# Two-layer trunk: state-space mixer, differential attention and gated FFNs

A Trainium2 kernel in raw Bass, and a series of changes to it. Each change is traced through the code, then its result is given.

The kernel runs a state-space mixer and a gated FFN, then attention and a second FFN, over 512 tokens of width 1,024. Weights arrive as units: the sync queue loads `raw`, ScalarE writes the high part `w_hi`, GpSimd or Vector writes the remainder `w_lo`, and PE multiplies from two alternating slots. The semaphores `hi_made`, `lo_made` and `unit_done` count units through all eight phases, so a wait on a count stands for all units below it. In the mixer, each of eight groups reloads broadcast running sums into `acs_bc` and their exponentials into `ecs_bc`, builds decay weights in `m_t`, and forms y on PE. Vector orders its own dependent steps through the `Chain` object, and hardware loops cover all trips except those written out before or after them.

## The inputs

The reference program's inputs, by name, type and shape:

~~~text
x: float32 [1, 512, 1024]
ssm_w_in: float32 [1, 1024, 6176]
ssm_conv_w: float32 [1, 4, 4096]
ssm_conv_b: float32 [1, 4096]
ssm_dt_bias: float32 [1, 32]
ssm_A_log: float32 [1, 32]
ssm_D: float32 [1, 32]
ssm_norm_g: float32 [1, 2048]
ssm_w_out: float32 [1, 2048, 1024]
attn_w_qkv: float32 [1, 1024, 3072]
attn_lambda_q1: float32 [1, 64]
attn_lambda_k1: float32 [1, 64]
attn_lambda_q2: float32 [1, 64]
attn_lambda_k2: float32 [1, 64]
attn_subln_g: float32 [1, 128]
attn_w_out: float32 [1, 1024, 1024]
norm_mix_pre: float32 [2, 1024]
norm_mix_post: float32 [2, 1024]
norm_ffn_pre: float32 [2, 1024]
norm_ffn_post: float32 [2, 1024]
ffn_w_up: float32 [2, 1024, 5632]
ffn_conv_w: float32 [2, 3, 5632]
ffn_conv_b: float32 [2, 5632]
ffn_w_down: float32 [2, 2816, 1024]
~~~

## The kernel

This version passes the check below. Parts that the changes do not touch are left out, as marked.

~~~python
import math
from contextlib import ExitStack, contextmanager
import numpy as np
import concourse.bass as bass
from concourse import mybir
F32 = mybir.dt.float32
F32R = mybir.dt.float32r
ALU = mybir.AluOpType
ACT = mybir.ActivationFunctionType
AX = mybir.AxisListType
P = 128
S = 512
NB = S // P
D = 1024
KC = D // P
DI = 2 * D
YC = DI // P
NG, HG, HD = 8, 4, 64
HS = NG * HG
SSM_T, FFN_T = 4, 3
NH, DH = 8, 64
DFF = 2816
FC = DFF // P
HU = FC // 2
UW = HU * P
EPS = 1e-6
LAMBDA_INIT = 0.8 - 0.6 * math.exp(-0.3 * 1)
MASKED = -1e30
NORM0 = 0
SSM0 = NORM0 + 8 * KC
SSMW = 4 * (SSM_T + 1) + 4
FFN0 = SSM0 + NG * SSMW
FFNW = 2 * (FFN_T + 1)
SUBLN = FFN0 + 2 * FC * FFNW
DTB = SUBLN + 1
ALOG = DTB + 1
NPAR = ALOG + 1
# ... lines 38 to 56 left out
class Chain:
    def __init__(self, sem):
        self.sem, self.n, self.dyn = sem, 0, 0
    def __call__(self, ins):
        ins.then_inc(self.sem, 1)
        self.n += 1
    def value(self):
        return self.n + self.dyn
    @contextmanager
    def loop(self, i, start, trips, per):
        first = self.n
        self.dyn = (i - start) * per
        yield
        assert self.n - first == per, (self.n - first, per)
        self.dyn = 0
        self.n = first + per * trips
def trunk(nc, x_in, w_mix, w_sout, w_up0, w_dn0, w_qkv, w_aout, w_up1, w_dn1, params, lam_in, out):
    ctx = ExitStack()
    with ctx:
        MIX, SOUT, UP0, DN0, QKV, AOUT, UP1, DN1 = PH = phases()
        dram_of = dict(zip(PH, (w_mix, w_sout, w_up0, w_dn0, w_qkv, w_aout, w_up1, w_dn1)))
        def sb(name, shape, dt=F32, scope=ctx):
            return scope.enter_context(nc.sbuf_tensor(name, shape, dt))
        def sem(name):
            return ctx.enter_context(nc.semaphore(name))
# ... lines 82 to 109 left out
        with ExitStack() as ssm:
# ... lines 111 to 138 left out
            prev = sb("prev", [P, NB - 1, HG, HD], scope=ssm)
            pdec = sb("pdec", [P, HG, HD], scope=ssm)
            yt = sb("yt", [P, 2, S], scope=ssm)
            zs = sb("zs", [P, 2, S], scope=ssm)
            tri = sb("tri", [P, P], scope=ssm)
            dt_tok = sb("dt_tok", [P, NB, HS], scope=ssm)
            nacs = sb("nacs", [P, NB, HS], scope=ssm)
            acs_tok = sb("acs_tok", [P, NB, HS], scope=ssm)
            wdec = sb("wdec", [P, NB, HS], scope=ssm)
            acs_g = sb("acs_g", [P, NB, HG], scope=ssm)
        with ExitStack() as ffn:
            h_hi = sb("h_hi", [P, FC, S], F32R, scope=ffn)
            h_lo = sb("h_lo", [P, FC, S], F32R, scope=ffn)
            ug_f = sb("ug_f", [P, FFN_T - 1 + S], scope=ffn)
            cg = sb("cg", [P, S], scope=ffn)
            cu = sb("cu", [P, S], scope=ffn)
            sg = sb("sg", [P, S], scope=ffn)
            hb = sb("hb", [P, S], scope=ffn)
        with ExitStack() as att:
# ... lines 158 to 175 left out
        bank = [ctx.enter_context(nc.psum_tensor(f"bank{i}", [P, S], F32)) for i in range(2)]
        b_norm = ctx.enter_context(nc.psum_tensor("b_norm", [P, S], F32))
        b_x = ctx.enter_context(nc.psum_tensor("b_x", [P, 2, S], F32))
        b_cb = ctx.enter_context(nc.psum_tensor("b_cb", [P, S], F32))
        b_y = ctx.enter_context(nc.psum_tensor("b_y", [P, 2, S], F32))
        scores_in = (b_x, b_y)
        b_tr, b_pv = b_cb, b_norm
        scratch = nc.dram_tensor("scratch", [2, HS, S], F32).ap()
# ... lines 184 to 198 left out
        dtv_ready, dtv_back, dt_ready, dt_back = (
            sem("dtv_ready"), sem("dtv_back"), sem("dt_ready"), sem("dt_back"))
        dt_in, dt_exp, al_exp, acs_ready, ecs_ready = (
            sem("dt_in"), sem("dt_exp"), sem("al_exp"), sem("acs_ready"), sem("ecs_ready"))
        dtr_ready, tok_ready, tot_ready, dec_in, dec_exp = (
            sem("dtr_ready"), sem("tok_ready"), sem("tot_ready"), sem("dec_in"), sem("dec_exp"))
        silu_ready = sem("silu_ready")
        trb_ready, trx_ready, cb_ready, st_ready, y_ready = (
            sem("trb_ready"), sem("trx_ready"), sem("cb_ready"), sem("st_ready"), sem("y_ready"))
        btok_ready, skip_ready, col_ready, seg_ready, seg_exp = (
            sem("btok_ready"), sem("skip_ready"), sem("col_ready"), sem("seg_ready"), sem("seg_exp"))
        xw_ready, cbm_ready, prev_ready, m_ready, cs_ready = (
            sem("xw_ready"), sem("cbm_ready"), sem("prev_ready"), sem("m_ready"), sem("cs_ready"))
        y_gated, ysq_ready, ysq_added, y_normed = (
            sem("y_gated"), sem("ysq_ready"), sem("ysq_added"), sem("y_normed"))
        yhi_ready, ylo_ready = sem("yhi_ready"), sem("ylo_ready")
        table_in = sem("table_in")
        gate_ready, hb_ready, hhi_ready, hlo_ready = (
            sem("gate_ready"), sem("hb_ready"), sem("hhi_ready"), sem("hlo_ready"))
        s_ready, s_taken, mx_ready, p_ready, a_ready, tr_ready, tr_copied = (
# ... lines 219 to 224 left out
        N_CONST = 19
        MIX_CHAIN = 4 * (SSM_T - 1) + 10
        ATT_CHAIN = 2 * (4 * 3 + 4)
# ... lines 228 to 233 left out
        def gain(layer, kind, m):
            c = NORM0 + (layer * 4 + kind) * KC + m
            return par[:, c:c + 1]
        def col(c):
            return par[:, bass.ds(c, 1)]
        def slot_of(ph, j):
            return (ph.U0 + j) % 2
        def acc_of(ph, j):
            return bank[(ph.Q0 + j) % 2]
        def load_unit(sp, ph, j, rep):
            slot = slot_of(ph, rep)
            if not (isinstance(j, int) and ph.U0 + j < 2):
                sp.wait_ge(lo_made, ph.U0 + j - 1)
            sp.dma_start(raw[:, slot, 0:ph.width], dram_of[ph][j]).then_inc(raw_in[slot], 16)
        def split_hi(act, ph, j, rep):
            slot, U = slot_of(ph, rep), ph.U0 + j
# ... lines 250 to 252 left out
            nc.scalar.activation(w_hi[:, slot, 0:ph.width], raw[:, slot, 0:ph.width],
                                 ACT.Copy).then_inc(hi_made, 1)
        def split_lo(pool, ph, j, rep):
            slot = slot_of(ph, rep)
            pool.wait_ge(hi_made, ph.U0 + j + 1)
            nc.gpsimd.tensor_tensor(w_lo[:, slot, 0:ph.width], raw[:, slot, 0:ph.width],
                                    w_hi[:, slot, 0:ph.width].bitcast(F32), ALU.subtract).then_inc(lo_made, 1)
        def split_lo_dve(dve, ph, j, rep=None):
            slot = slot_of(ph, j if rep is None else rep)
            dve.wait_ge(hi_made, ph.U0 + j + 1)
            nc.vector.tensor_tensor(w_lo[:, slot, 0:ph.width], raw[:, slot, 0:ph.width],
                                    w_hi[:, slot, 0:ph.width].bitcast(F32), ALU.subtract).then_inc(lo_made, 1)
        def ahead(split, eng, ph, j, rep=None):
            if isinstance(j, int) and j >= ph.units:
                k = PH.index(ph) + 1
                if k < len(PH):
                    split(eng, PH[k], j - ph.units, j - ph.units)
            else:
                split(eng, ph, j, j if rep is None else rep)
        def wait_bank(pe, ph, j):
            if isinstance(j, int) and j < 2:
                if ph.prev is not None:
                    pv = ph.prev
                    pe.wait_ge(evac[pv.kind], pv.before[pv.kind] + pv.chunks - 1 + j)
            else:
                pe.wait_ge(evac[ph.kind], ph.before[ph.kind] + j - 1)
        def product(acc, slot, c, hi, lo, first, last):
            wh, wl = w_hi[:, slot, c * P:(c + 1) * P], w_lo[:, slot, c * P:(c + 1) * P]
# ... lines 281 to 283 left out
        def in_unit(pe, ph, j, rep):
            pe.wait_ge(lo_made, ph.U0 + j + 1)
            wait_bank(pe, ph, j)
            for c in range(KC):
# ... lines 288 to 295 left out
        def norm_root(act, n):
            act.wait_ge(stat_ready, n + 1)
            nc.scalar.activation(root[:], b_norm[:, 0:NB], ACT.Sqrt, bias=eps[:]).then_inc(root_ready, 1)
        def norm_diag(dve, n, split=False):
            def on_diagonal(dst, r):
                return nc.vector.tensor_tensor(dst[:], ident[:].unsqueeze(1).to_broadcast([P, NB, P]),
                                               r.unsqueeze(2).to_broadcast([P, NB, P]), ALU.mult)
# ... lines 303 to 327 left out
        def norm_before(n):
            return norm_no[[k for k in sum_no if sum_no[k] == n - 1][0]]
# ... lines 330 to 363 left out
        GAINS = {0: (None, (0, 0)), 1: ((0, 1), (0, 2)), 2: ((0, 3), (1, 0)), 3: ((1, 1), (1, 2)), 4: ((1, 3), None)}
        POOL_ADDS = {b: (1, 3, 5) for b in range(1, 4)}
# ... lines 366 to 371 left out
        def wait_x_scaled(eng, b):
            wait_x(eng, b, KC - 1)
# ... lines 374 to 413 left out
            def add(m):
                pool.wait_ge(scaled, sum(len(POOL_ADDS[k]) for k in range(1, b)) + POOL_ADDS[b].index(m) + 1)
                nc.gpsimd.tensor_tensor(x[:, m, :], x[:, m, :], mbuf[:, m, :], ALU.add).then_inc(x_new_pool, 1)
# ... lines 417 to 503 left out
            def split(eng, ph, j, rep):
                if not (ph is SOUT and isinstance(j, int) and j in (2, 3)):
                    split_hi(eng, ph, j, rep)
# ... lines 507 to 510 left out
        def out_phase_pool(pool, ph, body, b, nxt=None):
            out_phase(pool, ph, body, split_lo, lambda m, rep, u: add_square(pool, f"post{b}", m, rep))
            boundary_pool(pool, b, nxt)
        def conv(dve, ph, j, rep, ug, taps, wcol, dst, n_conv, mid=None):
            dve.wait_ge(unit_done, ph.U0 + j + 1)
            if not (isinstance(n_conv, int) and n_conv == 0):
                dve.wait_ge(conv_ready, n_conv)
            nc.vector.tensor_tensor(ug[:, taps - 1:taps - 1 + S], acc_of(ph, rep)[:], r_pre[:],
                                    ALU.mult).then_inc(evac["in"], 1)
            dve.wait_ge(evac["in"], ph.before["in"] + j + 1)
            ch(nc.vector.tensor_scalar(dst, ug[:, taps - 1:taps - 1 + S], col(wcol + taps - 1), col(wcol + taps),
                                       ALU.mult, ALU.add))
            if mid is not None:
                mid()
            for t in range(taps - 1):
                dve.wait_ge(dve_done, ch.value())
                ins = nc.vector.scalar_tensor_tensor(dst, ug[:, t:t + S], col(wcol + t), dst, ALU.mult, ALU.add)
                if t < taps - 2:
                    ch(ins)
            ins.then_inc(conv_ready, 1)
        def mix_y_pe(pe, g):
            pe.wait_ge(m_ready, g)
            pe.wait_ge(cs_ready, g)
            pe.wait_ge(prev_ready, g)
            for jj in range(2):
                for c in range(NB):
                    for half in range(2):
# ... lines 538 to 541 left out
                        if c:
                            last = nc.tensor.matmul(dst, prev[:, c - 1, hh, :],
                                                    cs_t[:, hh, (c - 1) * P:c * P], start=False, stop=True)
            last.then_inc(y_ready, 1)
        def mix_pe(pe, g, skip_x0=False, before=True):
            if not skip_x0:
                in_unit(pe, MIX, 1 + 6 * g, 1)
# ... lines 549 to 558 left out
            if before:
                pe.wait_ge(ysq_added, g)
                pe.wait_ge(btok_ready, g)
                norm_stat(yt[:, 0, :], 1)
            if skip_x0:
# ... lines 564 to 575 left out
            if skip_x0:
                pe.wait_ge(tok_ready, 1)
                nc.tensor.matmul(b_cb[:, 0:NB * HS], last_row[:], acs_tok[:].rearrange("p c h -> p (c h)"),
                                 start=True, stop=True).then_inc(tot_ready, 1)
            if before:
                norm_bcast(pe, norm_no["group"] + g - 1, split=True)
# ... lines 582 to 602 left out
                last = nc.tensor.transpose(b_norm[:, c * P:(c + 1) * P], bT[:, c * P:(c + 1) * P], ident[:])
            last.then_inc(trb_ready, 1)
            in_unit(pe, MIX, 6 + 6 * g, 6)
            pe.wait_ge(xw_ready, g + 1)
            pe.wait_ge(btok_ready, g + 1)
            for c in range(NB - 1):
                last = nc.tensor.matmul(b_x[:, c // 2, (c % 2) * 2 * P:(c % 2) * 2 * P + 2 * P], btok[:, c, :],
                                        xdd[:, c, :, :].rearrange("p h d -> p (h d)"), start=True, stop=True)
            last.then_inc(st_ready, 1)
        def segments(act, g, first=False):
            act.wait_ge(col_ready, g + 1)
            act.wait_ge(acs_in, 16 * g + 16)
            if not first:
                act.wait_ge(y_ready, g)
            for hh in range(HG):
                for c in range(NB):
                    ins = nc.scalar.activation(m_t[:, hh, c * P:(c + 1) * P], acs_bc[:, hh, c * P:(c + 1) * P],
                                               ACT.Relu, bias=acs_g[:, c, hh:hh + 1], scale=-1.0)
            ins.then_inc(seg_ready, 1)
        def mix_act(act, g, first=False, proj=True, before=True, mid=None):
            def silu(dst, src):
                nc.scalar.activation(dst, src, ACT.Silu).then_inc(silu_ready, 1)
            if proj:
                ahead(split_hi, act, MIX, 3 + 6 * g, 3)
                act.wait_ge(conv_ready, 4 * g + 1)
                if before:
                    act.wait_ge(trx_ready, g)
                silu(xc[:, 0, :], cv_s[:])
                if first:
                    act.wait_ge(dt_in, 1)
                    nc.scalar.activation(t_e[:], t_w[:], ACT.Exp).then_inc(dt_exp, 1)
                    nc.scalar.activation(d_ea[:], par[0:HS, ALOG:ALOG + 1], ACT.Exp).then_inc(al_exp, 1)
                ahead(split_hi, act, MIX, 4 + 6 * g, 4)
            if before:
# ... lines 637 to 639 left out
            if proj:
                act.wait_ge(conv_ready, 4 * g + 2)
                silu(xc[:, 1, :], cv_s[:])
                if first:
                    act.wait_ge(acs_ready, 1)
                    nc.scalar.activation(d_z[:], d_acs[:], ACT.Exp).then_inc(ecs_ready, 1)
            if proj:
                ahead(split_hi, act, MIX, 5 + 6 * g, 5)
            if mid is not None:
                mid(0)
            if before:
                norm_root(act, norm_no["group"] + g - 1)
            if mid is not None:
                mid(1)
            if not proj:
                return
            if not first:
                segments(act, g)
            act.wait_ge(conv_ready, 4 * g + 3)
            if before:
                act.wait_ge(cb_ready, g)
            silu(bT[:], cv_s[:])
            ahead(split_hi, act, MIX, 6 + 6 * g, 6)
            act.wait_ge(conv_ready, 4 * g + 4)
            if before:
                act.wait_ge(cs_ready, g)
            silu(cT[:], cv_s[:])
            act.wait_ge(silu_ready, 6 * g + 2)
            for jj in range(2):
                nc.scalar.activation(yt[:, jj, :], xc[:, jj, :], ACT.Copy,
                                     scale=col(SSM0 + SSMW * g + 4 * (SSM_T + 1) + jj)).then_inc(skip_ready, 1)
            ahead(split_hi, act, MIX, 7 + 6 * g, 7)
            act.wait_ge(evac["in"], 6 * g + 6)
            silu(zs[:, 0, :], zs[:, 0, :])
            if first:
                act.wait_ge(dec_in, 1)
                nc.scalar.activation(wdec[:], wdec[:], ACT.Exp).then_inc(dec_exp, 1)
            act.wait_ge(trb_ready, g + 1)
            if before:
                act.wait_ge(st_ready, g)
            nc.scalar.activation(btok[:].rearrange("p c n -> p (c n)"), b_norm[:], ACT.Copy).then_inc(btok_ready, 1)
            if first:
                segments(act, g, True)
            act.wait_ge(seg_ready, g + 1)
            nc.scalar.activation(m_t[:], m_t[:], ACT.Exp, scale=-1.0).then_inc(seg_exp, 1)
            ahead(split_hi, act, MIX, 8 + 6 * g, 8)
            act.wait_ge(evac["in"], 6 * g + 7)
            silu(zs[:, 1, :], zs[:, 1, :])
        def add_y_squares(pool, g):
            pool.wait_ge(ysq_ready, 2 * g)
            nc.gpsimd.tensor_tensor(yt[:, 0, :], yt[:, 0, :], yt[:, 1, :], ALU.add).then_inc(ysq_added, 1)
        def mix_pool(pool, g, first=False):
            for c in range(6):
                if c == 0 and not first:
                    add_y_squares(pool, g)
                if c == 4:
                    pool.wait_ge(silu_ready, 6 * g + 4)
                    pool.wait_ge(ecs_in, 16 * g + 16)
                    if not first:
                        pool.wait_ge(y_ready, g)
                    nc.gpsimd.tensor_tensor(cs_t[:], cT[:, P:S].unsqueeze(1).to_broadcast([P, HG, S - P]),
                                            ecs_bc[:, :, P:S], ALU.mult).then_inc(cs_ready, 1)
        def y_at(k):
            return ybuf[:, k, :]
        def mix_conv(dve, g, c, first):
            if not (first and c == 0):
                dve.wait_ge(silu_ready, 6 * g + c if c else 6 * g - 2)
            conv(dve, MIX, 1 + 6 * g + c, 1 + c, ug_s, SSM_T, SSM0 + SSMW * g + (SSM_T + 1) * c, cv_s[:], 4 * g + c,
                 mid=lambda: ahead(split_lo_dve, dve, MIX, 3 + 6 * g + c, 3 + c))
        def y_gate_dve(dve, g):
            dve.wait_ge(y_ready, g)
            dve.wait_ge(skip_ready, 2 * g)
            dve.wait_ge(silu_ready, 6 * g)
            for jj in range(2):
# ... lines 714 to 717 left out
        def y_norm_dve(dve, g):
            dve.wait_ge(bc_ready, norm_no["group"] + g)
            dve.wait_ge(y_gated, 2 * g)
            dve.wait_ge(ysq_ready, 2 * g)
            for jj in range(2):
                nc.vector.scalar_tensor_tensor(
                    y_at(2 * g - 2 + jj), y_at(2 * g - 2 + jj),
                    col(SSM0 + SSMW * (g - 1) + 4 * (SSM_T + 1) + 2 + jj), b_norm[:],
                    ALU.mult, ALU.mult).then_inc(y_normed, 1)
        def dt_dve(dve):
            def step(ins):
                ch(ins)
                dve.wait_ge(dve_done, ch.value())
            dve.wait_ge(dtv_back, 1)
            step(nc.vector.tensor_copy(t_v[:], b_cb[:, 0:NB * HS]))
            nc.vector.scalar_tensor_tensor(t_w[:], t_v[:], -1.0, t_v[:], ALU.mult, ALU.min).then_inc(dt_in, 1)
            dve.wait_ge(dt_exp, 1)
            step(nc.vector.tensor_scalar(t_p[:], t_e[:], 2.0, None, ALU.add))
            step(nc.vector.reciprocal(t_p[:], t_p[:]))
            step(nc.vector.tensor_tensor(t_z[:], t_e[:], t_p[:], ALU.mult))
            step(nc.vector.tensor_tensor(t_w[:], t_z[:], t_z[:], ALU.mult))
            step(nc.vector.tensor_scalar(t_p[:], t_w[:], 1.0 / 15, None, ALU.mult))
            for k in (13, 11, 9, 7, 5, 3):
                step(nc.vector.scalar_tensor_tensor(t_p[:], t_p[:], 1.0 / k, t_w[:], ALU.add, ALU.mult))
            step(nc.vector.scalar_tensor_tensor(t_p[:], t_p[:], 1.0, t_z[:], ALU.add, ALU.mult))
            step(nc.vector.tensor_scalar(t_v[:], t_v[:], 0.0, None, ALU.max))
            nc.vector.scalar_tensor_tensor(dt_tok[:].rearrange("p c h -> p (c h)"), t_p[:], 2.0, t_v[:],
                                           ALU.mult, ALU.add).then_inc(dt_ready, 1)
        def acs_dve(dve):
            dve.wait_ge(al_exp, 1)
            dve.wait_ge(dt_back, 1)
            ch(nc.vector.tensor_scalar(d_e[:], b_cb[0:HS, :], d_ea[:], -1.0, ALU.mult, ALU.mult))
            dve.wait_ge(dve_done, ch.value())
            for c in range(NB):
                ins = nc.vector.tensor_tensor_scan(d_acs[:, c * P:(c + 1) * P], ones[0:HS, :],
                                                   d_e[:, c * P:(c + 1) * P], 0.0, ALU.mult, ALU.add)
            ins.then_inc(acs_ready, 1)
        def mix_dve(dve, g, first=False, proj=True, before=True, mid=None):
            if proj:
                if not first:
                    dve.wait_ge(seg_ready, g)
                    nc.vector.tensor_copy(acs_g[:], acs_tok[:, :, bass.ds(HG * g, HG)]).then_inc(col_ready, 1)
                mix_conv(dve, g, 0, first)
                if first:
                    dt_dve(dve)
            if before:
                y_gate_dve(dve, g)
            if proj:
                mix_conv(dve, g, 1, first)
                if first:
                    acs_dve(dve)
# ... lines 769 to 781 left out
            if proj:
# ... lines 783 to 785 left out
                if first:
                    dve.wait_ge(tot_ready, 1)
                    dve.wait_ge(dve_done, ch.value())
                    nc.vector.tensor_tensor(wdec[:].rearrange("p c h -> p (c h)"), b_cb[:, 0:NB * HS],
                                            nacs[:].rearrange("p c h -> p (c h)"), ALU.add).then_inc(dec_in, 1)
            if before:
                y_norm_dve(dve, g)
            if not proj:
                return
            if first:
                nc.vector.tensor_copy(acs_g[:], acs_tok[:, :, 0:HG]).then_inc(col_ready, 1)
            if first:
                dve.wait_ge(dec_exp, 1)
                ch(nc.vector.tensor_tensor(wdec[:], wdec[:], dt_tok[:], ALU.mult))
                dve.wait_ge(dve_done, ch.value())
            dve.wait_ge(trx_ready, g + 1)
            if not first:
                dve.wait_ge(st_ready, g)
            for wgt, dst in ((dt_tok, xdt), (wdec, xdd)):
                for half in range(2):
                    ins = nc.vector.tensor_tensor(
# ... lines 807 to 809 left out
                        ALU.mult)
            ins.then_inc(xw_ready, 1)
            dve.wait_ge(cb_ready, g + 1)
            if not first:
                dve.wait_ge(m_ready, g)
            nc.vector.tensor_tensor(cbm[:].rearrange("p (c l) -> p c l", c=NB),
                                    b_cb[:].rearrange("p (c l) -> p c l", c=NB),
                                    tri[:].unsqueeze(1).to_broadcast([P, NB, P]), ALU.mult).then_inc(cbm_ready, 1)
            dve.wait_ge(unit_done, 6 * g + 7)
            nc.vector.tensor_tensor(zs[:, 1, :], acc_of(MIX, 6)[:], r_pre[:], ALU.mult).then_inc(evac["in"], 1)
# ... lines 820 to 823 left out
            def st(c):
                return b_x[:, c // 2, (c % 2) * 2 * P:(c % 2) * 2 * P + 2 * P].rearrange("p (h d) -> p h d", h=HG)
            ch(nc.vector.tensor_copy(prev[:, 0, :, :], st(0)))
            for c in range(1, NB - 1):
                dve.wait_ge(dve_done, ch.value())
                ch(nc.vector.tensor_tensor(
                    pdec[:], prev[:, c - 1, :, :],
                    ecs_bc[:, :, (c + 1) * P - 1:(c + 1) * P].to_broadcast([P, HG, HD]), ALU.mult))
                dve.wait_ge(dve_done, ch.value())
                ins = nc.vector.tensor_tensor(prev[:, c, :, :], pdec[:], st(c), ALU.add)
                if c < NB - 2:
                    ch(ins)
            ins.then_inc(prev_ready, 1)
            dve.wait_ge(seg_exp, g + 1)
            dve.wait_ge(cbm_ready, g + 1)
            nc.vector.tensor_tensor(m_t[:], m_t[:], cbm[:].unsqueeze(1).to_broadcast([P, HG, S]),
                                    ALU.mult).then_inc(m_ready, 1)
            ahead(split_lo_dve, dve, MIX, 8 + 6 * g, 8)
        def y_split_act(act, ks):
            for k in ks:
                nc.scalar.activation(y_hi[:, k, :], y_at(k), ACT.Copy).then_inc(yhi_ready, 1)
        def y_split_dve(dve, ks):
            for k in ks:
                dve.wait_ge(yhi_ready, k + 1)
                nc.vector.tensor_tensor(y_lo[:, k, :], y_at(k), y_hi[:, k, :].bitcast(F32),
                                        ALU.subtract).then_inc(ylo_ready, 1)
        def ffn_pe(pe, up, dn, layer):
            with pe.Fori(1, FC) as m:
                in_unit(pe, up, 2 * m, 0)
                in_unit(pe, up, 2 * m + 1, 1)
            out_halves_pe(pe, dn, 0, h_hi, h_lo, HU, ready=lambda k: pe.wait_ge(hlo_ready, layer * FC + k + 1))
            with pe.Fori(1, KC // 2) as i:
                out_halves_pe(pe, dn, i, h_hi, h_lo, HU)
        def ffn_act(act, up, layer):
            def hidden_hi(m):
                act.wait_ge(hb_ready, layer * FC + m + 1)
                nc.scalar.activation(h_hi[:, m, :], hb[:], ACT.Copy).then_inc(hhi_ready, 1)
            def pair(m, first=False):
                if not first:
                    ahead(split_hi, act, up, 2 * m + 2, 2)
                    hidden_hi(m - 1)
                act.wait_ge(conv_ready, 4 * NG + layer * 2 * FC + 2 * m + 1)
                if not (first and layer == 0):
                    act.wait_ge(hb_ready, layer * FC + m)
                nc.scalar.activation(sg[:], cg[:], ACT.Silu).then_inc(gate_ready, 1)
                ahead(split_hi, act, up, 2 * m + 3, 3)
            pair(0, True)
            with act.Fori(1, FC - 1) as m:
                pair(m)
            pair(FC - 1)
            hidden_hi(FC - 1)
        def ffn_pool(pool, up):
            ahead(split_lo, pool, up, 3)
            with pool.Fori(1, FC - 1) as m:
                ahead(split_lo, pool, up, 2 * m + 2, 2)
                ahead(split_lo, pool, up, 2 * m + 3, 3)
            ahead(split_lo, pool, up, up.units)
            ahead(split_lo, pool, up, up.units + 1)
        def ffn_dve(dve, up, layer):
            base = layer * FC
            def hidden_lo(m):
                dve.wait_ge(hhi_ready, base + m + 1)
                nc.vector.tensor_tensor(h_lo[:, m, :], hb[:], h_hi[:, m, :].bitcast(F32),
                                        ALU.subtract).then_inc(hlo_ready, 1)
            def pair(m, first=False):
                n_conv = 4 * NG + 2 * base + 2 * m
                w = FFN0 + FFNW * base + FFNW * m
                if not (first and layer == 0):
                    dve.wait_ge(gate_ready, base + m)
                conv(dve, up, 2 * m, 0, ug_f, FFN_T, w, cg[:], n_conv)
                if not first:
                    hidden_lo(m - 1)
                if not (first and layer == 0):
                    dve.wait_ge(hb_ready, base + m)
                conv(dve, up, 2 * m + 1, 1, ug_f, FFN_T, w + FFN_T + 1, cu[:], n_conv + 1)
                dve.wait_ge(conv_ready, n_conv + 2)
                dve.wait_ge(gate_ready, base + m + 1)
                if not (first and layer == 0):
                    dve.wait_ge(hlo_ready, base + m)
                nc.vector.tensor_tensor(hb[:], sg[:], cu[:], ALU.mult).then_inc(hb_ready, 1)
            memzero = nc.vector.memset(ug_f[:, 0:FFN_T - 1], 0.0)
            ch(memzero)
            dve.wait_ge(dve_done, ch.value())
            pair(0, True)
            with dve.Fori(1, FC) as m, ch.loop(m, 1, FC - 1, 2 * (FFN_T - 1)):
                pair(m)
            hidden_lo(FC - 1)
        def use(h, name):
            if isinstance(h, int) and h == 1:
                return {"v": 0, "t0": 1, "t1": 2}[name]
            return 5 * h + (3 - 10) + {"t2": 0, "t3": 1, "v": 2, "t0": 3, "t1": 4}[name]
        def aout_start(pe, c):
            if c == 0:
                for j in range(2):
                    pe.wait_ge(lo_made, AOUT.U0 + j + 1)
                    wait_bank(pe, AOUT, j)
            pe.wait_ge(olo_ready, c + 1)
# ... lines 921 to 925 left out
        def att_pe(pe, h, b):
# ... lines 927 to 960 left out
            if one:
                pe.wait_ge(evac["in"], QKV.before["in"] + 3 * h)
                scores(0)
                scores(1)
# ... lines 965 to 1054 left out
        def att_dve(dve, h, b):
# ... lines 1056 to 1067 left out
            def biased(i):
# ... lines 1069 to 1076 left out
                nc.vector.tensor_reduce(nmx[:, sl, :], sc[:, sl, :, 0:keys], AX.X, ALU.max,
                                        negate=True).then_inc(mx_ready, 1)
            def combine(i):
                n, keys, sl = 4 * (h - 1) + i, (i + 1) * P, i % 2
# ... lines 1081 to 1083 left out
                if not (isinstance(h, int) and h == 1):
                    dve.wait_ge(tr_ready, (use(h - 1, f"t{i}") if i < 2 else use(h, f"t{i}")) + 1)
                ch(nc.vector.reciprocal(cf[:, sl, :], den[:, sl, :]))
                dve.wait_ge(dve_done, ch.value())
# ... lines 1088 to 1128 left out
        def att_rounds(eng, part, chained=None):
            part(eng, 0, 0)
            part(eng, 1, 1)
            with eng.Fori(1, NH // 2) as i:
                if chained is None:
                    part(eng, 2 * i, 0)
                    part(eng, 2 * i + 1, 1)
                else:
                    with ch.loop(i, 1, NH // 2 - 1, chained):
                        part(eng, 2 * i, 0)
                        part(eng, 2 * i + 1, 1)
            part(eng, NH, 0)
            part(eng, NH + 1, 1)
        block = ctx.enter_context(nc.Block())
        @block.sync
        def _(sp):
            load_unit(sp, MIX, 0, 0)
            sp.dma_start(par[:], params).then_inc(par_in, 16)
            load_unit(sp, MIX, 1, 1)
            for m in range(KC):
                sp.dma_start(x[:, m, :], x_in[:, m, :]).then_inc(x_in_s[m], 16)
            sp.dma_start(lam_v[:], lam_in.partition_broadcast(P)).then_inc(lam_in_s, 16)
            def group(g, first=False):
                for c in range(6):
                    if c == 4:
                        if first:
                            load_unit(sp, MIX, 1 + c, 1 + c)
                            sp.wait_ge(acs_ready, 1)
                            sp.dma_start(scratch[0], d_acs[:]).then_inc(acs_out, 16)
                            sp.wait_ge(ecs_ready, 1)
                            sp.dma_start(scratch[1], d_z[:]).then_inc(ecs_out, 16)
                            sp.wait_ge(acs_out, 16)
                            sp.wait_ge(ecs_out, 16)
                        else:
                            sp.wait_ge(seg_ready, g)
                            sp.wait_ge(prev_ready, g)
                            sp.wait_ge(cs_ready, g)
                        for k, (dst, done) in enumerate(((acs_bc, acs_in), (ecs_bc, ecs_in))):
                            rows = scratch[k, bass.ds(HG * g, HG), :]
                            sp.dma_start(dst[:], rows.partition_broadcast(P)).then_inc(done, 16)
                    if not (first and c in (0, 4)):
                        load_unit(sp, MIX, 1 + 6 * g + c, 1 + c)
            group(0, True)
            with sp.Fori(1, NG) as g:
                group(g)
            for ph in PH[1:]:
                with sp.Fori(0, ph.units // 2) as i:
                    load_unit(sp, ph, 2 * i, 0)
                    load_unit(sp, ph, 2 * i + 1, 1)
            for m in range(KC):
                wait_x(sp, 4, m)
                sp.dma_start(out[:, m, :], x[:, m, :]).then_inc(y_sent, 16)
            sp.wait_ge(y_sent, 16 * KC)
        @block.gpsimd
        def _(pool):
            n = 0
            def const(ins):
                nonlocal n
                ins.then_inc(consts, 1)
                n += 1
            def picked(tile, base, step, cmp, fill, width=P):
                pool.wait_ge(consts, n)
                const(nc.gpsimd.affine_select(out=tile, in_=tile, compare_op=cmp, fill=fill, base=base,
                                              pattern=[[step, width]], channel_multiplier=1))
            const(nc.gpsimd.memset(ident[:], 0.0))
            picked(ident[:], 0, -1, ALU.not_equal, 1.0)
            const(nc.gpsimd.memset(ones[:], 1.0))
            const(nc.gpsimd.memset(eps[:], EPS))
            for i, width in enumerate((D, DI // NG, 2 * DH)):
                const(nc.gpsimd.memset(mean_col[:, i:i + 1], 1.0 / width))
            for h in range(NH):
                const(nc.gpsimd.memset(slopes[:, h:h + 1], 2.0 ** (-8.0 * (h + 1) / NH)))
            const(nc.gpsimd.memset(tri[:], 0.0))
            picked(tri[:], 0, -1, ALU.is_gt, 1.0)
            const(nc.gpsimd.memset(last_row[:], 0.0))
            picked(last_row[:], -(P - 1), 0, ALU.not_equal, 1.0)
            assert n == N_CONST, n
            boundary_pool(pool, 0, MIX)
            mix_pool(pool, 0, first=True)
            with pool.Fori(1, NG) as g:
                mix_pool(pool, g)
            add_y_squares(pool, NG)
            pool.wait_ge(lo_made, SOUT.U0 + 2)
            out_phase_pool(pool, SOUT, out_halves, 1, UP0)
            ffn_pool(pool, UP0)
            out_phase_pool(pool, DN0, out_halves, 2, QKV)
            def distances():
                nc.gpsimd.iota(dist_i[:], [[1, S]], base=P - S, channel_multiplier=-1).then_inc(dist_made, 1)
                pool.wait_ge(dist_made, 1)
                nc.gpsimd.tensor_copy(dist[:], dist_i[:]).then_inc(dist_made, 1)
                pool.wait_ge(dist_made, 2)
                nc.gpsimd.affine_select(out=dist[:], in_=dist[:], compare_op=ALU.is_ge, fill=MASKED, base=S - P,
                                        pattern=[[-1, S]], channel_multiplier=1).then_inc(dist_made, 1)
            def att_pool(eng, h, b):
                for j in range(3):
                    if not (isinstance(h, int) and (h >= NH or h + j == 0)):
                        ahead(split_lo, eng, QKV, 3 * h + 2 + j, 3 * b + 2 + j)
                        if isinstance(h, int) and h == 0 and j == 1:
                            distances()
            att_rounds(pool, att_pool)
            out_phase_pool(pool, AOUT, out_wholes, 3, UP1)
            ffn_pool(pool, UP1)
            out_phase_pool(pool, DN1, out_halves, 4)
        @block.scalar
        def _(act):
            act.wait_ge(consts, N_CONST)
            split_hi(act, MIX, 0, 0)
            split_hi(act, MIX, 1, 1)
            act.wait_ge(par_in, 16)
            boundary_act(act, 0, MIX)
            mix_act(act, 0, first=True, before=False)
            with act.Fori(1, NG) as g:
                mix_act(act, g)
            act.wait_ge(y_normed, 2 * NG - 2)
            act.wait_ge(seg_ready, NG)
            act.wait_ge(prev_ready, NG)
            act.wait_ge(cs_ready, NG)
            y_split_act(act, range(YC // 2))
            def mid(done):
                if not done:
                    y_split_act(act, range(YC // 2, YC - 2))
                ahead(split_hi, act, SOUT, 2 + done)
            mix_act(act, NG, proj=False, mid=mid)
            for k in range(YC - 2, YC):
                act.wait_ge(y_normed, k + 1)
                y_split_act(act, [k])
            out_phase_act(act, SOUT, out_halves, 1, UP0)
            ffn_act(act, UP0, 0)
            out_phase_act(act, DN0, out_halves, 2, QKV)
            att_rounds(act, att_act)
            out_phase_act(act, AOUT, out_wholes, 3, UP1)
            ffn_act(act, UP1, 1)
            out_phase_act(act, DN1, out_halves, 4)
        @block.vector
        def _(dve):
            dve.wait_ge(par_in, 16)
            dve.wait_ge(consts, N_CONST)
            ch(nc.vector.memset(ug_s[:, 0:SSM_T - 1], 0.0))
            ch(nc.vector.tensor_copy(ones_r[:], ones[:]))
            split_lo_dve(dve, MIX, 0)
            split_lo_dve(dve, MIX, 1)
            boundary_dve(dve, 0, MIX)
            dve.wait_ge(unit_done, 1)
            nc.vector.tensor_tensor(d_v[:], bank[0][0:HS, :], r_pre[0:HS, :], ALU.mult).then_inc(evac["in"], 1)
            dve.wait_ge(evac["in"], 1)
            nc.vector.tensor_scalar(d_v[:], d_v[:], par[0:HS, DTB:DTB + 1], None, ALU.add).then_inc(dtv_ready, 1)
            mix_dve(dve, 0, first=True, before=False)
            with dve.Fori(1, NG) as g, ch.loop(g, 1, NG - 1, MIX_CHAIN):
                mix_dve(dve, g)
            y_split_dve(dve, range(YC // 2))
            mix_dve(dve, NG, proj=False, mid=lambda: y_split_dve(dve, range(YC // 2, YC - 2)))
            y_split_dve(dve, range(YC - 2, YC))
            boundary_dve(dve, 1, UP0)
            ffn_dve(dve, UP0, 0)
            dve.wait_ge(lam_in_s, 16)
            ch(nc.vector.tensor_tensor(lam_p[:], lam_v[:, 0:2 * DH], lam_v[:, 2 * DH:4 * DH], ALU.mult))
            dve.wait_ge(dve_done, ch.value())
            nc.vector.tensor_reduce(lam_s[:, 0:2], lam_p[:].rearrange("p (a d) -> p a d", a=2), AX.X,
                                    ALU.add).then_inc(lam_dots, 1)
            ch(nc.vector.tensor_scalar(gsub[:], par[:, SUBLN:SUBLN + 1], 1.0 - LAMBDA_INIT, None, ALU.mult))
            boundary_dve(dve, 2, QKV)
            att_rounds(dve, att_dve, chained=ATT_CHAIN)
            boundary_dve(dve, 3, UP1)
            ffn_dve(dve, UP1, 1)
            boundary_dve(dve, 4)
        @block.tensor
        def _(pe):
            pe.wait_ge(consts, N_CONST)
            boundary_pe(pe, 0, MIX)
            mix_pe(pe, 0, skip_x0=True, before=False)
            with pe.Fori(1, NG) as g:
                mix_pe(pe, g)
            def mid(q):
                if q == 0:
                    pe.wait_ge(ysq_added, NG)
                    norm_stat(yt[:, 0, :], 1)
                elif q == 1:
                    norm_bcast(pe, norm_no["group"] + NG - 1, split=True)
            mix_y_pe(pe, NG)
            out_halves_pe(pe, SOUT, 0, y_hi, y_lo, KC, ready=lambda k: pe.wait_ge(ylo_ready, k + 1), mid=mid)
            with pe.Fori(1, KC // 2) as i:
                out_halves_pe(pe, SOUT, i, y_hi, y_lo, KC)
            boundary_pe(pe, 1, UP0)
            ffn_pe(pe, UP0, DN0, 0)
            boundary_pe(pe, 2, QKV)
            att_rounds(pe, att_pe)
            aout_start(pe, KC - 1)
            with pe.Fori(1, KC // 2) as i:
                for s in range(2):
                    pe.wait_ge(lo_made, AOUT.U0 + 2 * i + s + 1)
                    wait_bank(pe, AOUT, 2 * i + s)
                    for c in range(KC):
                        last = product(acc_of(AOUT, s), slot_of(AOUT, s), c, o_hi[:, c, :], o_lo[:, c, :],
                                       c == 0, c == KC - 1)
                    last.then_inc(unit_done, 1)
            boundary_pe(pe, 3, UP1)
            ffn_pe(pe, UP1, DN1, 1)
            boundary_pe(pe, 4)
def _tiles(w, cols, k0=0, k1=None):
    part = w[k0:k1, cols:cols + P]
    return part.reshape(-1, P, P).transpose(1, 0, 2).reshape(P, -1)
def _halves(w):
    k = w.shape[0] // 2
    return np.stack([_tiles(w, (2 * i + s) * P, h * k, (h + 1) * k)
                     for i in range(KC // 2) for h in range(2) for s in range(2)])
def _by_chunk(v):
    return v.reshape(-1, P).T
# ... lines 1336 to 1363 left out
def kernel(**inputs):
# ... lines 1365 to 1392 left out
    args = [nc.dram_tensor(k, v.shape, F32, kind="ExternalInput").ap() for k, v in arrays.items()]
    out = nc.dram_tensor("out", (P, KC, S), F32, kind="ExternalOutput").ap()
# ... lines 1395 to 1398 left out
~~~

## The check

Each version is built for the chip and then run in the instruction-level simulator with its race detector on. The run must end, and the outputs must be finite and agree with the reference within bounds. A version can fail by a data race (a PSUM bank conflict among them), a semaphore race, a deadlock, NaN or inf, wrong values, a read of memory that it has not written, or a refusal by the build. The simulator fills memory that was never written with NaN and refuses most reads of bytes that still belong to an earlier tile.

## Change 1, to the kernel above

~~~diff
--- before.py
+++ after.py
@@ -872,13 +872,8 @@
                 pair(m)
             pair(FC - 1)
             hidden_hi(FC - 1)
-        def ffn_pool(pool, up):
-            ahead(split_lo, pool, up, 3)
-            with pool.Fori(1, FC - 1) as m:
-                ahead(split_lo, pool, up, 2 * m + 2, 2)
-                ahead(split_lo, pool, up, 2 * m + 3, 3)
-            ahead(split_lo, pool, up, up.units)
-            ahead(split_lo, pool, up, up.units + 1)
+        def ffn_pool(pool, dn):
+            pool.wait_ge(lo_made, dn.U0 + 2)
         def ffn_dve(dve, up, layer):
             base = layer * FC
             def hidden_lo(m):
@@ -890,12 +885,14 @@
                 w = FFN0 + FFNW * base + FFNW * m
                 if not (first and layer == 0):
                     dve.wait_ge(gate_ready, base + m)
-                conv(dve, up, 2 * m, 0, ug_f, FFN_T, w, cg[:], n_conv)
+                conv(dve, up, 2 * m, 0, ug_f, FFN_T, w, cg[:], n_conv,
+                     mid=None if first else lambda: ahead(split_lo_dve, dve, up, 2 * m + 2, 2))
                 if not first:
                     hidden_lo(m - 1)
                 if not (first and layer == 0):
                     dve.wait_ge(hb_ready, base + m)
-                conv(dve, up, 2 * m + 1, 1, ug_f, FFN_T, w + FFN_T + 1, cu[:], n_conv + 1)
+                conv(dve, up, 2 * m + 1, 1, ug_f, FFN_T, w + FFN_T + 1, cu[:], n_conv + 1,
+                     mid=lambda: ahead(split_lo_dve, dve, up, 2 * m + 3, 3))
                 dve.wait_ge(conv_ready, n_conv + 2)
                 dve.wait_ge(gate_ready, base + m + 1)
                 if not (first and layer == 0):
@@ -1208,7 +1205,6 @@
             with pool.Fori(1, NG) as g:
                 mix_pool(pool, g)
             add_y_squares(pool, NG)
-            pool.wait_ge(lo_made, SOUT.U0 + 2)
             out_phase_pool(pool, SOUT, out_halves, 1, UP0)
             ffn_pool(pool, UP0)
             out_phase_pool(pool, DN0, out_halves, 2, QKV)
~~~

The change moves the FFN up-projection low splits from GpSimd's `ffn_pool` to `conv` calls in `ffn_dve`, and drops GpSimd's `lo_made` wait before SOUT. Two things are to be checked: whether each unit split in the last trip of `ffn_dve`'s loop gets its own phase's width, and whether `lo_made` counts units in order at every Vector–GpSimd handover.

`in_unit` reads an up unit in `KC` = 8 chunks, 1,024 columns, and an up phase has 44 units, two for each of `FC` = 22. A down unit has `HU` = 11 chunks, 1,408 columns. `ahead` crosses to the next phase only when `isinstance(j, int) and j >= ph.units`. In `dve.Fori(1, FC)` the last `m` is 21, but it is a loop value, so units 44 and 45 take the `else` and keep `up`. `split_lo_dve` then writes `w_lo[:, slot, 0:ph.width]`, 1,024 columns, for what are DN0 units 0 and 1.

MIX and SOUT units are 1,024 wide as well, so columns 1,024 to 1,407 of `w_lo` have never been written. PE's first DN0 unit gets `HU` chunks, and `product` at `c` = 8 reads from column 1,024.

`lo_made` still gains one per unit. `ffn_pool(pool, UP0)` waits only for `UP0.U0 + 2`, and the SOUT wait is gone, so GpSimd has no wait on `lo_made` itself for Vector's last counts before SOUT and DN0. That concerns order alone; the columns are missing in every order.

Verdict: it reads memory that it has not written, or goes out of bounds.

Result: the version read memory that it had not written, or went out of bounds.

~~~text
RuntimeError: Attempt to read data for sbuf tensor w_lo (id: 9) accessed memory that's uninitialized
~~~

## Change 2, to the kernel above

This one passes the check and is taken as given; a later change starts from it.

~~~diff
--- before.py
+++ after.py
@@ -872,13 +872,8 @@
                 pair(m)
             pair(FC - 1)
             hidden_hi(FC - 1)
-        def ffn_pool(pool, up):
-            ahead(split_lo, pool, up, 3)
-            with pool.Fori(1, FC - 1) as m:
-                ahead(split_lo, pool, up, 2 * m + 2, 2)
-                ahead(split_lo, pool, up, 2 * m + 3, 3)
-            ahead(split_lo, pool, up, up.units)
-            ahead(split_lo, pool, up, up.units + 1)
+        def ffn_pool(pool, dn):
+            pool.wait_ge(lo_made, dn.U0 + 2)
         def ffn_dve(dve, up, layer):
             base = layer * FC
             def hidden_lo(m):
@@ -890,12 +885,14 @@
                 w = FFN0 + FFNW * base + FFNW * m
                 if not (first and layer == 0):
                     dve.wait_ge(gate_ready, base + m)
-                conv(dve, up, 2 * m, 0, ug_f, FFN_T, w, cg[:], n_conv)
+                conv(dve, up, 2 * m, 0, ug_f, FFN_T, w, cg[:], n_conv,
+                     mid=None if first else lambda: ahead(split_lo_dve, dve, up, 2 * m + 2, 2))
                 if not first:
                     hidden_lo(m - 1)
                 if not (first and layer == 0):
                     dve.wait_ge(hb_ready, base + m)
-                conv(dve, up, 2 * m + 1, 1, ug_f, FFN_T, w + FFN_T + 1, cu[:], n_conv + 1)
+                conv(dve, up, 2 * m + 1, 1, ug_f, FFN_T, w + FFN_T + 1, cu[:], n_conv + 1,
+                     mid=lambda: ahead(split_lo_dve, dve, up, 2 * m + 3, 3))
                 dve.wait_ge(conv_ready, n_conv + 2)
                 dve.wait_ge(gate_ready, base + m + 1)
                 if not (first and layer == 0):
@@ -905,8 +902,9 @@
             ch(memzero)
             dve.wait_ge(dve_done, ch.value())
             pair(0, True)
-            with dve.Fori(1, FC) as m, ch.loop(m, 1, FC - 1, 2 * (FFN_T - 1)):
+            with dve.Fori(1, FC - 1) as m, ch.loop(m, 1, FC - 2, 2 * (FFN_T - 1)):
                 pair(m)
+            pair(FC - 1)
             hidden_lo(FC - 1)
         def use(h, name):
             if isinstance(h, int) and h == 1:
@@ -1210,7 +1208,7 @@
             add_y_squares(pool, NG)
             pool.wait_ge(lo_made, SOUT.U0 + 2)
             out_phase_pool(pool, SOUT, out_halves, 1, UP0)
-            ffn_pool(pool, UP0)
+            ffn_pool(pool, DN0)
             out_phase_pool(pool, DN0, out_halves, 2, QKV)
             def distances():
                 nc.gpsimd.iota(dist_i[:], [[1, S]], base=P - S, channel_multiplier=-1).then_inc(dist_made, 1)
@@ -1227,7 +1225,7 @@
                             distances()
             att_rounds(pool, att_pool)
             out_phase_pool(pool, AOUT, out_wholes, 3, UP1)
-            ffn_pool(pool, UP1)
+            ffn_pool(pool, DN1)
             out_phase_pool(pool, DN1, out_halves, 4)
         @block.scalar
         def _(act):
~~~

## Change 3, on top of change 2

~~~diff
--- before.py
+++ after.py
@@ -1158,7 +1158,7 @@
                             sp.wait_ge(acs_out, 16)
                             sp.wait_ge(ecs_out, 16)
                         else:
-                            sp.wait_ge(seg_ready, g)
+                            sp.wait_ge(seg_exp, g)
                             sp.wait_ge(prev_ready, g)
                             sp.wait_ge(cs_ready, g)
                         for k, (dst, done) in enumerate(((acs_bc, acs_in), (ecs_bc, ecs_in))):
@@ -1238,7 +1238,7 @@
             with act.Fori(1, NG) as g:
                 mix_act(act, g)
             act.wait_ge(y_normed, 2 * NG - 2)
-            act.wait_ge(seg_ready, NG)
+            act.wait_ge(seg_exp, NG)
             act.wait_ge(prev_ready, NG)
             act.wait_ge(cs_ready, NG)
             y_split_act(act, range(YC // 2))
~~~

The change replaces `seg_ready` with `seg_exp` in two waits, the sync queue's before it reloads `acs_bc` and `ecs_bc`, and ScalarE's before `y_split_act`. Two things are to be checked: whether `seg_exp` reaching the awaited count implies that every read of `acs_bc` in `segments` has finished, and whether that count is reached without work queued behind either wait.

`segments` issues 16 activations that read `acs_bc`, `HG` = 4 times `NB` = 4, and the last one increments `seg_ready`. The Exp that increments `seg_exp` stands after `act.wait_ge(seg_ready, g + 1)` on the same queue, which is strict FIFO (the Trainium skill, "PSUM — Partial Sum Buffer"). So `seg_exp` at `g` implies `seg_ready` at `g`: the new waits are at least as strong as those in the version it starts from, and group g-1 has no read of `acs_bc` left. `ecs_bc` keeps its waits on `prev_ready` and `cs_ready`.

In `group(g)` the load at `c` = 3 is unit 6g+4, which waits for `lo_made` at 6g+3. That count includes unit 6g+2, which Vector splits at the end of `mix_dve(g - 1)`, after its own wait for `seg_exp` at g. The sync queue has therefore waited past that Exp before it meets the new line, and nothing behind the line feeds it.

ScalarE's wait for `NG` = 8 counts eight Exps, one for each of groups 0 to 7, all earlier on its own queue.

Verdict: it passes the check.

Result: the version passed the check.

## Change 4, to the kernel above

~~~diff
--- before.py
+++ after.py
@@ -145,7 +145,7 @@
             nacs = sb("nacs", [P, NB, HS], scope=ssm)
             acs_tok = sb("acs_tok", [P, NB, HS], scope=ssm)
             wdec = sb("wdec", [P, NB, HS], scope=ssm)
-            acs_g = sb("acs_g", [P, NB, HG], scope=ssm)
+            nac_g = sb("nac_g", [P, NB, HG], scope=ssm)
         with ExitStack() as ffn:
             h_hi = sb("h_hi", [P, FC, S], F32R, scope=ffn)
             h_lo = sb("h_lo", [P, FC, S], F32R, scope=ffn)
@@ -205,8 +205,8 @@
         silu_ready = sem("silu_ready")
         trb_ready, trx_ready, cb_ready, st_ready, y_ready = (
             sem("trb_ready"), sem("trx_ready"), sem("cb_ready"), sem("st_ready"), sem("y_ready"))
-        btok_ready, skip_ready, col_ready, seg_ready, seg_exp = (
-            sem("btok_ready"), sem("skip_ready"), sem("col_ready"), sem("seg_ready"), sem("seg_exp"))
+        btok_ready, skip_ready, nac_ready, seg_exp = (
+            sem("btok_ready"), sem("skip_ready"), sem("nac_ready"), sem("seg_exp"))
         xw_ready, cbm_ready, prev_ready, m_ready, cs_ready = (
             sem("xw_ready"), sem("cbm_ready"), sem("prev_ready"), sem("m_ready"), sem("cs_ready"))
         y_gated, ysq_ready, ysq_added, y_normed = (
@@ -609,16 +609,6 @@
                 last = nc.tensor.matmul(b_x[:, c // 2, (c % 2) * 2 * P:(c % 2) * 2 * P + 2 * P], btok[:, c, :],
                                         xdd[:, c, :, :].rearrange("p h d -> p (h d)"), start=True, stop=True)
             last.then_inc(st_ready, 1)
-        def segments(act, g, first=False):
-            act.wait_ge(col_ready, g + 1)
-            act.wait_ge(acs_in, 16 * g + 16)
-            if not first:
-                act.wait_ge(y_ready, g)
-            for hh in range(HG):
-                for c in range(NB):
-                    ins = nc.scalar.activation(m_t[:, hh, c * P:(c + 1) * P], acs_bc[:, hh, c * P:(c + 1) * P],
-                                               ACT.Relu, bias=acs_g[:, c, hh:hh + 1], scale=-1.0)
-            ins.then_inc(seg_ready, 1)
         def mix_act(act, g, first=False, proj=True, before=True, mid=None):
             def silu(dst, src):
                 nc.scalar.activation(dst, src, ACT.Silu).then_inc(silu_ready, 1)
@@ -653,8 +643,6 @@
                 mid(1)
             if not proj:
                 return
-            if not first:
-                segments(act, g)
             act.wait_ge(conv_ready, 4 * g + 3)
             if before:
                 act.wait_ge(cb_ready, g)
@@ -678,10 +666,15 @@
             if before:
                 act.wait_ge(st_ready, g)
             nc.scalar.activation(btok[:].rearrange("p c n -> p (c n)"), b_norm[:], ACT.Copy).then_inc(btok_ready, 1)
-            if first:
-                segments(act, g, True)
-            act.wait_ge(seg_ready, g + 1)
-            nc.scalar.activation(m_t[:], m_t[:], ACT.Exp, scale=-1.0).then_inc(seg_exp, 1)
+            act.wait_ge(nac_ready, g + 1)
+            act.wait_ge(acs_in, 16 * g + 16)
+            if before:
+                act.wait_ge(y_ready, g)
+            for hh in range(HG):
+                for c in range(NB):
+                    ins = nc.scalar.activation(m_t[:, hh, c * P:(c + 1) * P], acs_bc[:, hh, c * P:(c + 1) * P],
+                                               ACT.Exp, bias=nac_g[:, c, hh:hh + 1])
+            ins.then_inc(seg_exp, 1)
             ahead(split_hi, act, MIX, 8 + 6 * g, 8)
             act.wait_ge(evac["in"], 6 * g + 7)
             silu(zs[:, 1, :], zs[:, 1, :])
@@ -754,9 +747,6 @@
             ins.then_inc(acs_ready, 1)
         def mix_dve(dve, g, first=False, proj=True, before=True, mid=None):
             if proj:
-                if not first:
-                    dve.wait_ge(seg_ready, g)
-                    nc.vector.tensor_copy(acs_g[:], acs_tok[:, :, bass.ds(HG * g, HG)]).then_inc(col_ready, 1)
                 mix_conv(dve, g, 0, first)
                 if first:
                     dt_dve(dve)
@@ -792,8 +782,9 @@
                 y_norm_dve(dve, g)
             if not proj:
                 return
-            if first:
-                nc.vector.tensor_copy(acs_g[:], acs_tok[:, :, 0:HG]).then_inc(col_ready, 1)
+            if not first:
+                dve.wait_ge(seg_exp, g)
+            nc.vector.tensor_copy(nac_g[:], nacs[:, :, bass.ds(HG * g, HG)]).then_inc(nac_ready, 1)
             if first:
                 dve.wait_ge(dec_exp, 1)
                 ch(nc.vector.tensor_tensor(wdec[:], wdec[:], dt_tok[:], ALU.mult))
@@ -836,8 +827,8 @@
             ins.then_inc(prev_ready, 1)
             dve.wait_ge(seg_exp, g + 1)
             dve.wait_ge(cbm_ready, g + 1)
-            nc.vector.tensor_tensor(m_t[:], m_t[:], cbm[:].unsqueeze(1).to_broadcast([P, HG, S]),
-                                    ALU.mult).then_inc(m_ready, 1)
+            nc.vector.scalar_tensor_tensor(m_t[:], m_t[:], 1.0, cbm[:].unsqueeze(1).to_broadcast([P, HG, S]),
+                                           ALU.min, ALU.mult).then_inc(m_ready, 1)
             ahead(split_lo_dve, dve, MIX, 8 + 6 * g, 8)
         def y_split_act(act, ks):
             for k in ks:
@@ -1160,7 +1151,7 @@
                             sp.wait_ge(acs_out, 16)
                             sp.wait_ge(ecs_out, 16)
                         else:
-                            sp.wait_ge(seg_ready, g)
+                            sp.wait_ge(seg_exp, g)
                             sp.wait_ge(prev_ready, g)
                             sp.wait_ge(cs_ready, g)
                         for k, (dst, done) in enumerate(((acs_bc, acs_in), (ecs_bc, ecs_in))):
@@ -1240,7 +1231,7 @@
             with act.Fori(1, NG) as g:
                 mix_act(act, g)
             act.wait_ge(y_normed, 2 * NG - 2)
-            act.wait_ge(seg_ready, NG)
+            act.wait_ge(seg_exp, NG)
             act.wait_ge(prev_ready, NG)
             act.wait_ge(cs_ready, NG)
             y_split_act(act, range(YC // 2))
~~~

The change replaces the Relu pass and Exp with one Exp biased by `nac_g`, and clamps `m_t` at 1.0 in the Vector multiply by `cbm`. Two things are to be checked: whether the clamped `m_t` equals the former decay for every Exp result, overflow included, and whether `nac_g`, `acs_bc` and `m_t` are rewritten only after the previous group's reads.

`d_e` is dt times exp(ALOG) times -1.0, and `tensor_tensor_scan` sums it from 0.0 over each 128-token chunk, so the sums fall from token to token. The Exp now takes the sum at column l minus the sum at partition p. For l below p this is positive, up to 127 steps of dt times exp(ALOG), and no printed line bounds it. Fp32 overflows at 88.7, an average step of 0.70; the softplus of zero alone is 0.69. The former Relu removed this half before the Exp. `ALU.min` with 1.0 comes an instruction later, when Exp has already written +inf into `m_t` where p is large and l small.

In arithmetic the min of +inf and 1.0 is 1.0 and `tri` zeroes `cbm` there, so the product would be 0; the version still fails by the inf that Exp itself produces.

The second place holds. Vector waits for `seg_exp` at `g` before rewriting `nac_g`, the sync queue does so before reloading `acs_bc`, and ScalarE waits for `y_ready` at `g`, after PE's reads of `m_t`.

Verdict: it produces NaN or inf.

Result: the version produced NaN or inf.

~~~text
NonfiniteError: dt.float32@acs_bc_set+1024:[[2048, 128], [1, 128]]_acted has 10 nonfinite elements, 0.06103515625%
~~~

## Change 5, to the kernel above

~~~diff
--- before.py
+++ after.py
@@ -678,10 +678,8 @@
             if before:
                 act.wait_ge(st_ready, g)
             nc.scalar.activation(btok[:].rearrange("p c n -> p (c n)"), b_norm[:], ACT.Copy).then_inc(btok_ready, 1)
-            if first:
-                segments(act, g, True)
             act.wait_ge(seg_ready, g + 1)
-            nc.scalar.activation(m_t[:], m_t[:], ACT.Exp, scale=-1.0).then_inc(seg_exp, 1)
+            nc.scalar.activation(m_t[:], m_t[:], ACT.Exp).then_inc(seg_exp, 1)
             ahead(split_hi, act, MIX, 8 + 6 * g, 8)
             act.wait_ge(evac["in"], 6 * g + 7)
             silu(zs[:, 1, :], zs[:, 1, :])
@@ -690,6 +688,7 @@
             nc.gpsimd.tensor_tensor(yt[:, 0, :], yt[:, 0, :], yt[:, 1, :], ALU.add).then_inc(ysq_added, 1)
         def mix_pool(pool, g, first=False):
             for c in range(6):
+                ahead(split_lo, pool, MIX, 3 + c + 6 * g, 3 + c)
                 if c == 0 and not first:
                     add_y_squares(pool, g)
                 if c == 4:
~~~

The change removes the first group's `segments` call and the Exp's `scale=-1.0`, and adds a `split_lo` per step of the loop in `mix_pool`. Two things are to be checked: whether `seg_ready` reaches `g + 1` with `m_t` holding exponents of the right sign in every group, and whether each MIX unit's `w_lo` is written once with one `lo_made` increment.

`seg_ready` is incremented only in `segments`, and the diff leaves only the call under `if not first:`. In group 0 the count stays 0 while ScalarE asks for `g + 1` = 1, so it would park there. Without `scale=-1.0`, the Exp would also take the Relu result with a positive sign, giving growth in place of decay. Both faults come later in the run: ScalarE reaches that wait only after `conv_ready` at 1, which ends the convolution discussed next.

For `g` = 0, `c` = 0, `mix_pool` now calls `split_lo` on MIX unit 3, slot 1, after waiting for `hi_made` at 4. Vector's `mix_conv(dve, g, 0, first)` already splits `3 + 6 * g + c` = 3 in its `mid`, with the same wait, slot and 1,024 columns.

Neither engine waits for the other, so two writes to `w_lo` slot 1 are unordered. Unit 3 also adds two to `lo_made`. The count reaches 4 after the first of the two, which lets the load of unit 5 overwrite unit 3's `raw` slot while the other split still reads it, so a chip is exposed too.

Verdict: it fails with a data race.

Result: the version failed with a data race.

~~~text
RaceCondition: Single-core race (core 0)
WRITE(w_lo) without proper synchronization with prior op WRITE(w_lo) which is Pool instruction #32, but this WRITE is only synchronized with Pool instructions through #31.
Prior Instruction I-412 :  PL TensorTensor wait:S[hi_made]>=4 out=[dt.float32r@w_lo_set+1408:[[2816, 128], [1, 1024]]] in=[dt.float32@raw_set+1408:[[2816, 128], [1, 1024]], dt.float32@w_hi_set+1408:[[2816, 128], [1, 1024]]] op=AluOpType.subtract  update:S[lo_made]++1
Current Instruction I-2203 : DVE TensorTensor wait:S[hi_made]>=4 out=[dt.float32r@w_lo_set+1408:[[2816, 128], [1, 1024]]] in=[dt.float32@raw_set+1408:[[2816, 128], [1, 1024]], dt.float32@w_hi_set+1408:[[2816, 128], [1, 1024]]] op=AluOpType.subtract  update:S[lo_made]++1
~~~
